# Per-head sums and their broadcast in the RWKV key norm and group norm, moved to row- and column-tiled matmuls, with the PSUM banks, constants and waits that go with it

A Trainium2 kernel in raw Bass, reviewed for correctness before it was run.

## The reference

~~~python
import math
import jax, jax.numpy as jnp
from jax import lax
import numpy as np
D_MODEL = 1024
BATCH = 1
SEQ = 256
DEPTH = 1
MIX_WIDTH = D_MODEL
HEAD_DIM = 64
RWKV_WIDTH = MIX_WIDTH // 2
RWKV_HEADS = RWKV_WIDTH // HEAD_DIM
MOBA_WIDTH = MIX_WIDTH - RWKV_WIDTH
MOBA_HEADS = MOBA_WIDTH // HEAD_DIM
DECAY_LORA = 64
ICLR_LORA = 64
GATE_LORA = 128
DECAY_SCALE = math.exp(-0.5)
GN_EPS = 64e-5
MOBA_BLOCK = 256
MOBA_TOPK = 3
MOBA_Q_CHUNK = 32
MEM_LEN = 256
XATTN_HEADS = 4
XATTN_HEAD_DIM = D_MODEL // XATTN_HEADS
D_FF = 4 * D_MODEL
NORM_EPS = 1e-6
RWKV_IN = 3 * RWKV_WIDTH + DECAY_LORA + ICLR_LORA + GATE_LORA
MOBA_IN = 3 * MOBA_WIDTH
IN_WIDTH = RWKV_IN + MOBA_IN
kernel_name = "hymba_rwkv7_moba_xattn_sqrelu"
def rms_norm(x, g):
    xf = x.astype(jnp.float32)
    y = xf * lax.rsqrt(jnp.mean(xf * xf, axis=-1, keepdims=True) + NORM_EPS)
    return y * g.astype(jnp.float32)
def rwkv7_time_mix(z, mu, w0, w_up, a0, a_up, g_up, k_k, k_a, r_k, ln_w, ln_b):
    z = z.astype(jnp.float32)
    B, T, _ = z.shape
    H, N = RWKV_HEADS, HEAD_DIM
    z_prev = jnp.pad(z, ((0, 0), (1, 0), (0, 0)))[:, :-1]
    z = z + (z_prev - z) * mu
    r, k, v, wd, ad, gd = jnp.split(
        z, [RWKV_WIDTH, 2 * RWKV_WIDTH, 3 * RWKV_WIDTH,
            3 * RWKV_WIDTH + DECAY_LORA, 3 * RWKV_WIDTH + DECAY_LORA + ICLR_LORA], axis=-1)
    decay = jnp.exp(-DECAY_SCALE * jax.nn.sigmoid(w0 + jnp.tanh(wd) @ w_up))
    a = jax.nn.sigmoid(a0 + ad @ a_up)
    g = jax.nn.sigmoid(gd) @ g_up
    kk = k * k_k
    k = k * (1.0 + (a - 1.0) * k_a)
    hd = lambda t: t.reshape(B, T, H, N)
    r, k, v, decay, a, kk = hd(r), hd(k), hd(v), hd(decay), hd(a), hd(kk)
    kk = kk / jnp.maximum(jnp.sqrt(jnp.sum(kk * kk, axis=-1, keepdims=True)), 1e-12)
    def step(S, inp):
        r_t, w_t, k_t, v_t, kk_t, a_t = inp
        sa = jnp.einsum('bhvk,bhk->bhv', S, -kk_t)
        S = (S * w_t[:, :, None, :] + sa[..., None] * (kk_t * a_t)[:, :, None, :]
             + v_t[..., None] * k_t[:, :, None, :])
        y = jnp.einsum('bhvk,bhk->bhv', S, r_t)
        return S, y
    tm = lambda t: jnp.swapaxes(t, 0, 1)
    S0 = jnp.zeros((B, H, N, N), jnp.float32)
    _, ys = lax.scan(step, S0, (tm(r), tm(decay), tm(k), tm(v), tm(kk), tm(a)))
    y = tm(ys)
    m = jnp.mean(y, axis=-1, keepdims=True)
    var = jnp.mean((y - m) ** 2, axis=-1, keepdims=True)
    y = ((y - m) * lax.rsqrt(var + GN_EPS)).reshape(B, T, RWKV_WIDTH) * ln_w + ln_b
    bonus = jnp.sum(r * k * r_k, axis=-1, keepdims=True) * v
    return (y + bonus.reshape(B, T, RWKV_WIDTH)) * g
def moba_attention(q, k, v):
    B, T, _ = q.shape
    H, D, BLK, QC = MOBA_HEADS, HEAD_DIM, MOBA_BLOCK, MOBA_Q_CHUNK
    Tp = ((T + BLK - 1) // BLK) * BLK
    nb = Tp // BLK
    nc = Tp // QC
    pad = lambda t: jnp.pad(t, ((0, 0), (0, Tp - T), (0, 0))).reshape(B, Tp, H, D).transpose(0, 2, 1, 3)
    q, k, v = pad(q), pad(k), pad(v)
    kb = k.reshape(B, H, nb, BLK, D)
    vb = v.reshape(B, H, nb, BLK, D)
    kmean = jnp.mean(kb.astype(jnp.float32), axis=3)
    gate = jnp.einsum('bhtd,bhnd->bhtn', q.astype(jnp.float32), kmean)
    own = jnp.arange(Tp) // BLK
    past = jnp.arange(nb)[None, :] < own[:, None]
    gate = jnp.where(past, gate, -jnp.inf)
    n_sel = min(MOBA_TOPK, nb)
    _, idx = lax.top_k(gate, n_sel)
    valid = idx < own[None, None, :, None]
    scale = HEAD_DIM ** -0.5
    chunk = lambda t: jnp.moveaxis(t.reshape(B, H, nc, QC, *t.shape[3:]), 2, 0)
    gather = jax.vmap(jax.vmap(lambda t, i: t[i]))
    def attend(args):
        c, q_c, idx_c, val_c = args
        q0 = c * QC
        ob = q0 // BLK
        k_own = lax.dynamic_index_in_dim(kb, ob, axis=2, keepdims=False)
        v_own = lax.dynamic_index_in_dim(vb, ob, axis=2, keepdims=False)
        k_sel = gather(kb, idx_c)
        v_sel = gather(vb, idx_c)
        s_sel = jnp.einsum('bhqd,bhqnkd->bhqnk', q_c, k_sel).astype(jnp.float32) * scale
        s_sel = jnp.where(val_c[..., None], s_sel, -jnp.inf).reshape(B, H, QC, n_sel * BLK)
        s_own = jnp.einsum('bhqd,bhkd->bhqk', q_c, k_own).astype(jnp.float32) * scale
        qpos = q0 + jnp.arange(QC)
        kpos = ob * BLK + jnp.arange(BLK)
        s_own = jnp.where(kpos[None, :] <= qpos[:, None], s_own, -jnp.inf)
        p = jax.nn.softmax(jnp.concatenate([s_sel, s_own], axis=-1), axis=-1)
        p_sel = p[..., :n_sel * BLK].reshape(B, H, QC, n_sel, BLK)
        p_own = p[..., n_sel * BLK:]
        return (jnp.einsum('bhqnk,bhqnkd->bhqd', p_sel, v_sel.astype(jnp.float32))
                + jnp.einsum('bhqk,bhkd->bhqd', p_own, v_own.astype(jnp.float32)))
    outs = lax.map(attend, (jnp.arange(nc), chunk(q), chunk(idx), chunk(valid)))
    out = jnp.moveaxis(outs, 0, 2).reshape(B, H, Tp, D)[:, :, :T]
    return out.transpose(0, 2, 1, 3).reshape(B, T, MOBA_WIDTH)
def memory_cross_attention(u, m, w_q, w_kv, w_o):
    B, T, _ = u.shape
    q = (u @ w_q).reshape(B, T, XATTN_HEADS, XATTN_HEAD_DIM)
    k, v = jnp.split(m @ w_kv, 2, axis=-1)
    k = k.reshape(B, MEM_LEN, XATTN_HEADS, XATTN_HEAD_DIM)
    v = v.reshape(B, MEM_LEN, XATTN_HEADS, XATTN_HEAD_DIM)
    s = jnp.einsum('bthd,bmhd->bhtm', q, k).astype(jnp.float32) * (XATTN_HEAD_DIM ** -0.5)
    p = jax.nn.softmax(s, axis=-1)
    o = jnp.einsum('bhtm,bmhd->bthd', p, v.astype(jnp.float32)).reshape(B, T, D_MODEL)
    return o @ w_o
def setup_inputs(seed: int = 0) -> dict:
    key = jax.random.key(seed)
    ks = jax.random.split(key, 26)
    L = DEPTH
    f32 = jnp.float32
    nrm = lambda k, shape, s: jax.random.normal(k, shape, f32) * s
    return {
        "x": nrm(ks[0], (BATCH, SEQ, D_MODEL), 1.0),
        "mem": nrm(ks[1], (BATCH, MEM_LEN, D_MODEL), 1.0),
        "norm_mix": 1.0 + nrm(ks[2], (L, D_MODEL), 0.02),
        "w_in": nrm(ks[3], (L, D_MODEL, IN_WIDTH), D_MODEL ** -0.5),
        "rwkv_mu": jax.random.uniform(ks[4], (L, RWKV_IN), f32),
        "rwkv_w0": jax.random.uniform(ks[5], (L, RWKV_WIDTH), f32, -3.0, 1.0),
        "rwkv_w_up": nrm(ks[6], (L, DECAY_LORA, RWKV_WIDTH), 0.1 * DECAY_LORA ** -0.5),
        "rwkv_a0": nrm(ks[7], (L, RWKV_WIDTH), 0.1),
        "rwkv_a_up": nrm(ks[8], (L, ICLR_LORA, RWKV_WIDTH), 0.1 * ICLR_LORA ** -0.5),
        "rwkv_g_up": nrm(ks[9], (L, GATE_LORA, RWKV_WIDTH), GATE_LORA ** -0.5),
        "rwkv_k_k": 0.85 + nrm(ks[10], (L, RWKV_WIDTH), 0.02),
        "rwkv_k_a": 1.0 + nrm(ks[11], (L, RWKV_WIDTH), 0.02),
        "rwkv_r_k": nrm(ks[12], (L, RWKV_HEADS, HEAD_DIM), 0.1),
        "rwkv_ln_w": 1.0 + nrm(ks[13], (L, RWKV_WIDTH), 0.02),
        "rwkv_ln_b": nrm(ks[14], (L, RWKV_WIDTH), 0.01),
        "w_mix_out": nrm(ks[15], (L, MIX_WIDTH, D_MODEL), MIX_WIDTH ** -0.5),
        "norm_xattn": 1.0 + nrm(ks[16], (L, D_MODEL), 0.02),
        "norm_mem": 1.0 + nrm(ks[17], (L, D_MODEL), 0.02),
        "w_xq": nrm(ks[18], (L, D_MODEL, D_MODEL), D_MODEL ** -0.5),
        "w_xkv": nrm(ks[19], (L, D_MODEL, 2 * D_MODEL), D_MODEL ** -0.5),
        "w_xo": nrm(ks[20], (L, D_MODEL, D_MODEL), D_MODEL ** -0.5),
        "norm_ffn": 1.0 + nrm(ks[21], (L, D_MODEL), 0.02),
        "w_ff1": nrm(ks[22], (L, D_MODEL, D_FF), D_MODEL ** -0.5),
        "w_ff2": nrm(ks[23], (L, D_FF, D_MODEL), D_FF ** -0.5),
        "norm_final": 1.0 + nrm(ks[24], (D_MODEL,), 0.02),
    }
def reference(x, mem, norm_mix, w_in, rwkv_mu, rwkv_w0, rwkv_w_up, rwkv_a0, rwkv_a_up,
              rwkv_g_up, rwkv_k_k, rwkv_k_a, rwkv_r_k, rwkv_ln_w, rwkv_ln_b, w_mix_out,
              norm_xattn, norm_mem, w_xq, w_xkv, w_xo, norm_ffn, w_ff1, w_ff2, norm_final):
    h = x.astype(jnp.float32)
    for l in range(DEPTH):
        u = rms_norm(h, norm_mix[l])
        z = u @ w_in[l]
        y_rwkv = rwkv7_time_mix(z[..., :RWKV_IN], rwkv_mu[l], rwkv_w0[l], rwkv_w_up[l],
                                rwkv_a0[l], rwkv_a_up[l], rwkv_g_up[l], rwkv_k_k[l],
                                rwkv_k_a[l], rwkv_r_k[l], rwkv_ln_w[l], rwkv_ln_b[l])
        q, k, v = jnp.split(z[..., RWKV_IN:], 3, axis=-1)
        y_moba = moba_attention(q, k, v)
        h = h + jnp.concatenate([y_rwkv, y_moba], axis=-1) @ w_mix_out[l]
        h = h + memory_cross_attention(rms_norm(h, norm_xattn[l]), rms_norm(mem, norm_mem[l]),
                                       w_xq[l], w_xkv[l], w_xo[l])
        a = jnp.square(jax.nn.relu(rms_norm(h, norm_ffn[l]) @ w_ff1[l]))
        h = h + a @ w_ff2[l]
    return rms_norm(h, norm_final).astype(x.dtype)
_drawn_inputs = setup_inputs
def setup_inputs(seed=0):
    import zlib
    import numpy as np
    out = dict(_drawn_inputs(seed))
    spreads = {}
    factors = {'norm_mix': 3.729,
     'rwkv_w_up': 8.0,
     'rwkv_a0': 3.055,
     'rwkv_a_up': 3.557,
     'rwkv_k_k': 200.0,
     'rwkv_k_a': 6.699,
     'rwkv_ln_w': 49.143,
     'rwkv_ln_b': 172.425,
     'norm_xattn': 8.0,
     'norm_mem': 8.0,
     'norm_ffn': 16.98,
     'norm_final': 23.547}
    for name, (base, spread) in spreads.items():
        noise = np.random.default_rng([zlib.crc32(name.encode()), seed]).standard_normal(out[name].shape)
        drawn = base * np.exp(spread * noise) if base else spread * noise
        out[name] = __import__('jax').numpy.asarray(drawn.astype(out[name].dtype))
    for name, factor in factors.items():
        out[name] = (out[name] * factor).astype(out[name].dtype)
    return out
~~~

## The kernel before

This version passed the check below.

Parts that the change does not touch are left out, as marked.

~~~python
import math
from contextlib import ExitStack
import concourse.bass as bass
from concourse import mybir
D, T, M = 1024, 256, 256
KT = D // 128
RW, NH, HD = 512, 8, 64
NP = RW // 128
CH, BLK = 32, 16
NCH = T // CH
NG, NU = 4, 16
DECAY = math.exp(-0.5)
GN_EPS, NORM_EPS = 64e-5, 1e-6
XH, XD = 4, 256
NF = 8
NT = T // 128
NRAW, NSPLIT = 3, 3
NEG = -1e30
PARAMS = [("norm_mix", 8), ("norm_mem", 8), ("norm_xattn", 8), ("norm_ffn", 8), ("norm_final", 8),
          ("rwkv_mu", 14), ("rwkv_w0", 4), ("rwkv_a0", 4), ("rwkv_k_k", 4), ("rwkv_k_a", 4),
          ("rwkv_r_k", 4), ("rwkv_ln_w", 4), ("rwkv_ln_b", 4)]
ROW = {}
for _n, _c in PARAMS:
    ROW[_n] = sum(c for _, c in ROW.values()), _c
NROW = sum(c for _, c in PARAMS)
# ... lines 26 to 43 left out
UNITS = units()
# ... lines 45 to 47 left out
OUTS = []
# ... lines 49 to 51 left out
OUT_OF_HALF = {_s: _o for _o, _x in enumerate(OUTS) for _s in range(_x[1], _x[2] + 1)}
FIRST = {_x[3]: _o for _o, _x in reversed(list(enumerate(OUTS)))}
KIND = {_x[3]: [_o for _o, _y in enumerate(OUTS) if _y[3] == _x[3]] for _x in OUTS}
LAST = {_x[3]: _o for _o, _x in enumerate(OUTS)}
QUARTERS = []
# ... lines 57 to 73 left out
BEGUN, DONE = {}, {}
# ... lines 75 to 77 left out
ENDS = {DONE[_x[2]]: _o for _o, _x in enumerate(OUTS)}
AFTER = {_q + 1: _o for _q, _o in ENDS.items()}
def nth(o):
    return sum(x[3] == OUTS[o][3] for x in OUTS[:o])
def build(nc, io, out):
    f32, f32r = mybir.dt.float32, mybir.dt.float32r
    ALU, ACT, AX = mybir.AluOpType, mybir.ActivationFunctionType, mybir.AxisListType
    ctx = ExitStack()
    with ctx:
        def sb(name, shape, dt=f32):
            return ctx.enter_context(nc.sbuf_tensor(name, shape, dt))
        def sem(name):
            return ctx.enter_context(nc.semaphore(name))
# ... lines 91 to 110 left out
        small = sb("small", [128, 16])
        s0 = sb("s0", [128, NP, T])
        s1 = sb("s1", [128, NP, T])
        s2 = sb("s2", [128, NP, T])
        s3 = sb("s3", [128, NP, T])
        s4 = sb("s4", [128, NP, T])
        AR = sb("AR", [128, NP, NT, 2, 128])
        btok = sb("btok", [128, NT, RW])
        U = sb("U", [128, 2 * NH, 128])
        X = sb("X", [128, 4, 512])
        neu = sb("neu", [128, 5, 4, 128])
        pend = sb("pend", [128, NP, NCH])
        par = sb("par", [128, NROW])
        onemu = sb("onemu", [128, 14])
        ident = sb("ident", [128, 128])
        ones = sb("ones", [128, 128])
        hblock = sb("hblock", [128, 128])
        masks = sb("masks", [128, 5, CH])
        causal = sb("causal", [128, 384])
        ind = sb("ind", [128, 2])
        side = sb("side", [128, 2])
        eye = sb("eye", [128, HD])
        eps = sb("eps", [128, 2])
        row_sum = sb("row_sum", [128, 4])
        one_k_a = sb("one_k_a", [128, NP])
        ktok, vtok = by_token(zT[:, 4:8, :]), by_token(zT[:, 0:4, :])
        prow = prob[:, 0, 0:128]
        stage = [xval, by_token(xkey[:, :, :])]
        reset = flat(X[:, :, :])[:, 0:NP * T]
        whole = flat(X[:, :, :])[:, 1024:1024 + 5 * 128].rearrange("p (m c) -> p m c", m=5)
        halves = flat(neu[:, 4, :, :])[:, 0:5 * 2 * CH].rearrange("p (m a t) -> p m a t", m=5, a=2)
        PHI = flat(X[:, :, :])[:, 0:6 * 256].rearrange("p (c h k) -> p c h k", c=6, h=NP)
        powers = [flat(neu[:, i, :, :]).rearrange("p (u t) -> p u t", u=NU) for i in range(5)]
        turned = flat(neu[:, 1, :, :]).rearrange("p (t s) -> p t s", t=BLK)
        low = flat(neu[:, 2, :, :])[:, 0:BLK * BLK].rearrange("p (t s) -> p t s", t=BLK)
        rank_one = flat(neu[:, 2, :, :])[:, BLK * BLK:2 * BLK * BLK]
        wide = [flat(neu[:, i, :, :]).rearrange("p (t s) -> p t s", t=BLK) for i in (0, 1)]
        sources = [flat(s3[:, :, :])[:, 0:512], flat(s3[:, :, :])[:, 512:1024], flat(s4[:, :, :])[:, 0:512], flat(s4[:, :, :])[:, 512:1024]]
        hsum = sb("hsum", [128, NT * NH])
        hwide = AR[:, 2:4, :, :, :].rearrange("p a n b t -> p (a n b t)")
        lora_up = flat(U[:, 0:4, :])
        gate_up = AR[:, 0, :, :, :].rearrange("p n a t -> p (n a t)")
        xqT = zT[:, 0:8, :]
        sq_out = neu[:, :, :, :].rearrange("p a b c -> p (a b c)")[:, 0:D]
        diagonal = [x.rearrange("p (n c) -> p n c", n=NT) for x in (prob[:, 1, 0:256], probT[:, 0, 0:256])]
        xprob, xprobT = flat(prob[:, :, :])[:, 0:512].rearrange("p (n c) -> p n c", n=NT), \
            flat(probT[:, :, :])[:, 0:512].rearrange("p (n c) -> p n c", n=NT)
        square, square_sum = s1[:, 0:2, :], s2[:, 0:2, :]
        h_tok, ostage = xval, by_token(xkey[:, :, :])
        gain_out, hid_sq = flat(s0[:, :, :]), flat(s3[:, :, :]).rearrange("p (n c) -> p n c", n=2)
        fin = sb("fin", [128, 10])
        r_sq, sq_sum, first_sum, root = fin[:, 0:2], fin[:, 2:6], fin[:, 6:8], fin[:, 8:10]
        bank = [ctx.enter_context(nc.psum_tensor(f"bank{i}", [128, 512], f32)) for i in range(8)]
# ... lines 164 to 223 left out
        def unit_of(g, j):
            return g // 2, 4 * (g % 2) + j
        def tokens_of(n):
            return slice(128 * n, 128 * n + 128)
        def source(c):
# ... lines 229 to 250 left out
        def _(sp):
# ... lines 252 to 277 left out
            for u in range(2, len(UNITS)):
# ... lines 279 to 281 left out
                if u == len(UNITS) - 8:
                    sp.wait_ge(dve_gate, 4)
                    sp.dma_start(gain_out, io["norm_final"].unsqueeze(0).to_broadcast([128, D])).then_inc(gain_in, 16)
            o = out.rearrange("b (n p) d -> p (b n) d", p=128)
            for n in range(NT):
                for j, done in enumerate((act_final, dve_final)):
                    c = slice(512 * j, 512 * j + 512)
                    sp.wait_ge(done, n + 1)
                    sp.dma_start(o[:, n, c], ostage[:, n, c]).then_inc(out_done, 16)
            sp.wait_ge(out_done, 64)
        @block.gpsimd
        def _(pool):
            n = [0]
            def link(ins):
                n[0] += 1
                ins.then_inc(pool_link, 1)
                pool.wait_ge(pool_link, n[0])
            def select(ap, pattern, base, cm, op=ALU.is_ge, fill=0.0):
                link(nc.gpsimd.affine_select(out=ap, in_=ap, compare_op=op, fill=fill, base=base,
                                             pattern=pattern, channel_multiplier=cm))
            link(nc.gpsimd.memset(ident[:, :], 0.0))
            select(ident[:, :], [[-1, 128]], 0, 1, ALU.not_equal, 1.0)
            nc.gpsimd.memset(eps[:, 0:1], NORM_EPS)
            nc.gpsimd.memset(ones[:, :], 1.0 / D).then_inc(pool_const, 1)
            for t, v in ((hblock, 1.0 / HD), (ind, 1.0),
                         (causal, 0.0)):
                nc.gpsimd.memset(t[:], v)
            nc.gpsimd.memset(reset, 1.0)
            nc.gpsimd.memset(whole[:, :, :], 1.0)
            link(nc.gpsimd.memset(eps[:, 1:2], GN_EPS))
            link(nc.gpsimd.memset(reset.rearrange("p (c t) -> p c t", t=CH)[:, :, 0:1], 0.0))
            hb = hblock[:, :].rearrange("p (b k) -> p b k", b=2)
            select(hb, [[-HD, 2], [0, HD]], 0, 1)
            select(hb, [[HD, 2], [0, HD]], HD - 1, -1)
            select(ind[:, :], [[-HD, 2]], 0, 1)
            select(ind[:, :], [[HD, 2]], HD - 1, -1)
            for part in range(4):
                m = whole[:, part, :]
                select(m, [[1, 128]], 0 if part % 2 else -1, -1)
                select(m.rearrange("p (c r) -> p c r", r=CH), [[-CH, 128 // CH], [0, CH]], 0, 1)
            m = whole[:, 4, :]
            select(m, [[1, 128]], -1, -1)
            mb = m.rearrange("p (c r) -> p c r", r=BLK)
            select(mb, [[-BLK, 128 // BLK], [0, BLK]], 0, 1)
            select(mb, [[BLK, 128 // BLK], [0, BLK]], BLK - 1, -1)
            link(nc.gpsimd.tensor_tensor(whole[:, 0, :], whole[:, 0, :], whole[:, 4, :], ALU.subtract))
            link(nc.gpsimd.tensor_tensor(halves.rearrange("p m a t -> p m (a t)"), whole[:, :, 0:2 * CH],
                                         whole[:, :, 2 * CH:4 * CH], ALU.add))
            link(nc.gpsimd.tensor_tensor(masks[:, :, :], halves[:, :, 0, :], halves[:, :, 1, :], ALU.add))
            nc.gpsimd.affine_select(out=causal[:, 0:128], in_=causal[:, 0:128], compare_op=ALU.is_ge, fill=NEG, base=0,
                                    pattern=[[-1, 128]], channel_multiplier=1)
            nc.gpsimd.affine_select(out=causal[:, 128:384], in_=causal[:, 128:384], compare_op=ALU.is_ge, fill=NEG, base=128,
                                    pattern=[[-1, 256]], channel_multiplier=1).then_inc(pool_const, 1)
            pool.wait_ge(dve_q, 4)
# ... lines 336 to 353 left out
        def _(pe):
# ... lines 355 to 487 left out
            def params(part):
                if part == 0:
                    pe.wait_ge(mix_in, 16)
                    turn_op(B[5][:, 0:8], prow[0:8, :], ident[0:8, 0:8]).then_inc(pe_params, 1)
                else:
                    pe.wait_ge(params_in, 16 * (len(PARAMS) - 1))
                    pe.wait_ge(dve_params, 1)
                    turn_op(B[5][:, 0:NROW], prow[0:NROW, :], ident[0:NROW, 0:NROW]).then_inc(pe_params, 1)
            def load(m, q):
                if m == 0:
# ... lines 498 to 512 left out
            def spread(m):
# ... lines 514 to 517 left out
                for n in range(NT):
                    last = mm(B[5][:, tokens_of(n)], ones[:, :], diagonal[m][:, n, :], start=True, stop=True)
                last.then_inc(pe_spread_rms, 1)
            def rms(i):
# ... lines 522 to 527 left out
                else:
                    pe.wait_ge(act_turn, XH)
                    for n in range(NT):
                        for a in range(2):
                            last = mm(B[5][:, n:n + 1], square_sum[:, a, tokens_of(n)], ones[:, 0:1],
                                      start=(a == 0), stop=(a == 1))
                last.then_inc(pe_square, 1)
            def lora():
                pe.wait_ge(lora_in, 32)
                pe.wait_ge(act_gates, 1)
                pe.wait_ge(dve_op, 4)
                pe.wait_ge(dve_copy, 4)
                for lo in (0, 64):
                    for p in range(NP):
                        last = mm(B[lo // 32 + p // 2][:, (p % 2) * T:(p % 2) * T + T],
                                  lora_up[lo:lo + 64, tokens_of(p)], zT[lo:lo + 64, 12, :], start=True, stop=True)
                last.then_inc(pe_lora, 1)
            def head_sums(src, signal):
                for n in range(NT):
                    for p in range(NP):
                        c = NH * n + 2 * p
                        last = mm(B[0][:, c:c + 2], src[:, p, tokens_of(n)], ind[:, :], start=True, stop=True)
                last.then_inc(signal, 1)
            def spread_heads(banks, signal):
                for p in range(NP):
                    for n in range(NT):
                        c = NH * n + 2 * p
                        o = (p % 2) * T + 128 * n
                        last = turn_op(B[banks[p // 2]][:, o:o + 128],
                                       hwide[:, HD * c:HD * c + 128], ident[:, :])
                last.then_inc(signal, 1)
            def by_pair(banks, lhs, rhs, signal):
                for p in range(NP):
                    last = mm(B[banks[p // 2]][:, (p % 2) * T:(p % 2) * T + T], lhs(p), rhs(p), start=True, stop=True)
                last.then_inc(signal, 1)
            def key_sums():
                pe.wait_ge(pool_const, 2)
                pe.wait_ge(act_kk, 1)
                pe.wait_ge(act_lora, 1)
                head_sums(s4, pe_kk)
            def keys(step):
                if step:
                    return
                pe.wait_ge(dve_kkinv, 1)
                spread_heads((1, 2), pe_spread)
            def tokens():
                pe.wait_ge(dve_tails, 1)
                pe.wait_ge(dve_kk_all, 1)
                for src, b in ((s0, 0), (s1, 2)):
                    for n in range(NT):
                        for p in range(NP):
                            last = turn_op(B[b + n][:, tokens_of(p)], src[:, p, tokens_of(n)], ident[:, :])
                last.then_inc(pe_btok, 1)
            def vtokens():
                pe.wait_ge(dve_shift, 7)
                pe.wait_ge(act_btok, 1)
                pe.wait_ge(dve_ktok, 1)
                for n in range(NT):
                    for p in range(NP):
                        last = turn_op(B[1 + n][:, tokens_of(p)], zT[:, 8 + p, tokens_of(n)], ident[:, :])
                last.then_inc(pe_vtok, 1)
            def bonus():
                pe.wait_ge(act_btok, 1)
                pe.wait_ge(dve_ktok, 1)
                pe.wait_ge(dve_reads, 1)
                by_pair((3, 0), lambda p: hblock[:, :], lambda p: s2[:, p, :], pe_bonus)
            def chunk(c):
                return slice(CH * c, CH * c + CH)
            def mats(n, p):
                if n == 0 and p == 0:
                    pe.wait_ge(act_vtok, 1)
                    pe.wait_ge(dve_bonus, 1)
                for i, src in enumerate((s3, s4)):
                    for c, e in ((c, e) for c in range(4) for e in range(2)):
                        r, o = slice(HD * e, HD * e + HD), 128 * p + 64 * i
# ... lines 603 to 691 left out
            def state(c):
                if c == 1:
                    pe.wait_ge(act_source, 2)
                else:
                    pe.wait_ge(dve_state, c - 1)
                for h in range(NH):
                    o = 64 * (h // 2)
                    last = mm(B[c % 2][rows(h), o:o + 64], PHI[rows(h), c - 1, h // 2, :], states(c - 1)[rows(h), o:o + 64],
                              start=True, stop=True)
                last.then_inc(pe_state, 1)
            def states_out():
                pe.wait_ge(dve_state, NCH - 2)
                for p in range(NP):
                    for c, h in ((c, h) for c in range(1, NCH) for h in (2 * p, 2 * p + 1)):
                        o = T * ((h // 2) % 2) + CH * c
                        last = mm(B[h // 4][rows(h), o:o + CH], states(c - 1)[rows(h), 64 * (h // 2):64 * (h // 2) + 64],
                                  s1[rows(h), h // 2, CH * c:CH * c + CH], start=True, stop=True)
                last.then_inc(pe_states_out, 1)
            def center():
                pe.wait_ge(dve_states_out, 1)
                by_pair((2, 3), lambda p: hblock[:, :], lambda p: s0[:, p, :], pe_mean)
            def deviation():
                pe.wait_ge(act_dev, 1)
                head_sums(s1, pe_var)
            def normalize():
                pe.wait_ge(dve_std, 1)
                spread_heads((1, 2), pe_norm)
            def gate():
                pe.wait_ge(gate_in, 16)
                by_pair((0, 3), lambda p: gate_up[:, tokens_of(p)], lambda p: zT[:, 13, :], pe_gate)
            def pair_scores(i):
                if i == 0:
                    pe.wait_ge(out_taken, FIRST["mq"] + 4)
                    pe.wait_ge(dve_op, 8)
                else:
                    pe.wait_ge(act_mix_v, i)
                    pe.wait_ge(dve_mix_v, i)
                for n, e in ((n, e) for n in range(NT) for e in range(2)):
                    r, keys = slice(HD * e, HD * e + HD), 128 * (n + 1)
                    last = mm(B[4 + e][:, 128 * n:128 * n + keys], mqk[r, i, tokens_of(n)], mqk[r, 4 + i, 0:keys],
                              start=True, stop=True)
                last.then_inc(pe_pair, 1)
            def pair_flip(i):
                pe.wait_ge(dve_weigh, i + 1)
                for e in range(2):
                    for k in range(3):
                        last = turn_op(B[4 + e][:, tokens_of(k)], prob[:, e, tokens_of(k)], ident[:, :])
                last.then_inc(pe_flip, 1)
            def pair_values(i):
# ... lines 741 to 743 left out
                for e in range(2):
                    mm(B[5][HD * e:HD * e + HD, 0:256], mval[:, 0, cols(2 * i + e)], probT[:, e, 0:256], start=True, stop=False)
                for e in range(2):
                    last = mm(B[5][HD * e:HD * e + HD, 128:256], mval[:, 1, cols(2 * i + e)], probT[:, e, 256:384],
                              start=False, stop=True)
                last.then_inc(pe_mix_v, 1)
            def scores(h):
# ... lines 751 to 932 left out
        def _(act):
# ... lines 934 to 996 left out
            def stats(m):
# ... lines 998 to 1009 left out
                r = row_sum[:, 2 * m:2 * m + 2]
                op(r, r, ACT.Sqrt, scale=1.0 / D, bias=eps[:, 0:1]).then_inc(act_root, 1)
            def rms(i):
                if i == 3:
# ... lines 1014 to 1016 left out
                act.wait_ge(out_taken, FIRST["mix"] + 4)
                op(rinv[:, 0, :], B[5][:, 0:T], ACT.Sqrt, bias=eps[:, 0:1]).then_inc(act_rms, 1)
            def gates():
                act.wait_ge(dve_shift, 1)
# ... lines 1021 to 1029 left out
            def decays():
                act.wait_ge(dve_sums, 1)
                op(s2[:, :, :], s1[:, :, :], ACT.Exp, scale=-DECAY)
                op(s0[:, :, :], s0[:, :, :], ACT.Exp, scale=-DECAY)
                op(s1[:, :, :], s1[:, :, :], ACT.Exp, scale=DECAY).then_inc(act_exp, 1)
            def key_sums():
                act.wait_ge(dve_shift, 3)
# ... lines 1037 to 1039 left out
            def key_norm():
                act.wait_ge(dve_kk, 1)
                op(hsum[:, :], hsum[:, :], ACT.Sqrt).then_inc(act_kkroot, 1)
            def factor():
                act.wait_ge(dve_A, 1)
# ... lines 1045 to 1066 left out
            def outq(part):
                act.wait_ge(pe_outq, 2)
                for c in ((0, 1), (2, 3))[part]:
                    if c >= 2:
                        act.wait_ge(dve_q, c - 1)
                    op(s0[:, :, :].rearrange("p a (n c t) -> p n a c t", n=NT, c=4)[:, :, :, c, :], by_side(B[c][:, 0:256]),
                       ACT.Copy).then_inc(act_out, 1)
            def source_out(b):
                act.wait_ge(pe_psi, 1)
                n = 512 if b < 3 else 256
                op(sources[b][:, 0:n], B[b][:, 0:n], ACT.Copy).then_inc(act_source, 1)
            def deviation():
                act.wait_ge(dve_center, 1)
                op(s1[:, :, :], s0[:, :, :], ACT.Square).then_inc(act_dev, 1)
            def deviation_root():
                act.wait_ge(pe_var, 1)
                op(hsum[:, :], B[0][:, 0:NT * NH], ACT.Sqrt, scale=1.0 / HD, bias=eps[:, 1:2]).then_inc(act_std, 1)
            def gate(b):
                act.wait_ge(dve_gate, b + 1)
                op(op_hi[0][:, 2 * b:2 * b + 2, :], s0[:, 2 * b:2 * b + 2, :], ACT.Copy).then_inc(act_gate, 1)
            def pair_scores(i):
                act.wait_ge(dve_pair, i + 1)
                for e, n in ((e, n) for e in range(2) for n in range(NT)):
                    p = prob[:, e, 128 * n:128 * n + 128 * (n + 1)]
                    last = op(p, p, ACT.Exp, bias=small[:, 2 * n + e:2 * n + e + 1],
                              accum_out=small[:, 4 + 2 * n + e:5 + 2 * n + e])
                last.then_inc(act_pair, 1)
            def pair_flip(i):
                act.wait_ge(pe_flip, i + 1)
# ... lines 1096 to 1101 left out
            def scores(h):
                act.wait_ge(dve_scores, h + 1)
                for n in range(NT):
                    p = xprob[:, n, :]
                    last = op(p, p, ACT.Exp, bias=small[:, n:n + 1],
                              accum_out=small[:, 2 + n:3 + n])
                last.then_inc(act_prob, 1)
# ... lines 1109 to 1118 left out
            def finish():
                for i, (n, j) in enumerate(((0, 0), (1, 0), (0, 1), (1, 1))):
# ... lines 1121 to 1129 left out
                    op(root[:, n:n + 1], sq_sum[:, i:i + 1], ACT.Sqrt, scale=1.0 / D,
                       bias=first_sum[:, n:n + 1]).then_inc(act_hroot, 1)
                    act.wait_ge(dve_hinv, n + 1)
                    act.wait_ge(dve_hgain, n + 1)
                    out_half = ostage[:, n, 0:512]
                    op(out_half, out_half, ACT.Copy, scale=root[:, n:n + 1]).then_inc(act_final, 1)
            load(0, 0)
            load(0, 1)
# ... lines 1138 to 1395 left out
        def _(dve):
# ... lines 1397 to 1414 left out
            def take(o):
                what, j = OUTS[o][3:5]
                if wide_of(OUTS[o][0]):
# ... lines 1418 to 1423 left out
                    ts(values_of[:, n, 512 * (j // 2):512 * (j // 2) + 512], dense_bank[o % 2][:, :],
                       row_sum[:, 2 * m + n:2 * m + n + 1], None, ALU.mult).then_inc(out_taken, 1)
                    return
                dve.wait_ge(dense_mm, OUTS[o][2] + 1)
                src = pair(dense_bank[o % 2][:, :])
                if what in ("mix", "xo"):
# ... lines 1430 to 1433 left out
                    dve.wait_ge(out_taken, o)
                    tt(h, src, h, ALU.add).then_inc(out_taken, 1)
                    return
                n = nth(o)
# ... lines 1438 to 1454 left out
                if o == 0:
                    tt(dst[:, 0, :], first_out[0], rinv[:, 0, :], ALU.mult)
                    tt(dst[:, 1, :], first_out[1], rinv[:, 0, :], ALU.mult).then_inc(out_taken, 1)
                    return
                tt(dst, src, rinv[:, r:r + 1, :].to_broadcast([128, 2, T]), ALU.mult).then_inc(out_taken, 1)
            def shift(n, j):
                dve.wait_ge(act_rest, n + 1)
# ... lines 1462 to 1479 left out
            def square(n):
# ... lines 1481 to 1483 left out
                x = tmp[:, n % 2, :]
                stt(out=hid_sq[:, n % 2, :], in0=x, scalar=0.0, in1=x, op0=ALU.max, op1=ALU.mult).then_inc(dve_square, 1)
            def hidden(n):
                dve.wait_ge(act_hidden, n + 1)
# ... lines 1488 to 1490 left out
            def params(part):
                dve.wait_ge(pe_params, part + 1)
                if part == 0:
                    cp(par[:, 0:8], B[5][:, 0:8]).then_inc(dve_params, 1)
                    return
                link(cp(par[:, 8:NROW], B[5][:, 8:NROW]))
                r = ROW["rwkv_mu"][0]
                ts(onemu[:, :], par[:, r:r + 14], -1.0, 1.0, ALU.mult, ALU.add)
                r = ROW["rwkv_k_a"][0]
                ts(one_k_a[:, :], par[:, r:r + NP], -1.0, 1.0, ALU.mult, ALU.add).then_inc(dve_params, 1)
                dve.wait_ge(dve_params, 2)
            def load(m, q):
# ... lines 1503 to 1513 left out
            def copies(half):
                for q in (2 * half, 2 * half + 1):
                    dve.wait_ge(act_op, q + 1)
                    cp(hT[:, 2 * q:2 * q + 2, :], pair(B[q][:, :])).then_inc(dve_copy, 1)
            def diagonal_of(m):
                dve.wait_ge(act_root, m + 1)
                r = row_sum[:, 2 * m:2 * m + 2]
                link(nc.vector.reciprocal(r, r))
                for n in range(NT):
                    last = ts(diagonal[m][:, n, :], ident[:, :], row_sum[:, 2 * m + n:2 * m + n + 1], float(D), ALU.mult, ALU.mult)
                last.then_inc(dve_diag, 1)
            def spread_copy(m):
                dve.wait_ge(pe_spread_rms, m + 1)
                cp(rinv[:, m, :], B[5][:, 0:T]).then_inc(dve_rms, 1)
            def rms(i):
                if i == 3:
                    dve.wait_ge(pe_square, 2)
                    link(ts(r_sq, B[5][:, 0:2], NORM_EPS, None, ALU.add))
                    nc.vector.reciprocal(r_sq, r_sq).then_inc(dve_rms, 1)
                    return
                dve.wait_ge(act_rms, i - 1)
                nc.vector.reciprocal(rinv[:, 0, :], rinv[:, 0, :]).then_inc(dve_rms, 1)
            def sums():
                dve.wait_ge(act_lora, 1)
                dve.wait_ge(pool_const, 2)
                link(nc.vector.tensor_tensor_scan(out=flat(s1[:, :, :]), data0=reset, data1=flat(s0[:, :, :]),
                                                  initial=0.0, op0=ALU.mult, op1=ALU.add))
                tt(s0[:, :, :], s1[:, :, :], s0[:, :, :], ALU.subtract).then_inc(dve_sums, 1)
            def widen(signal):
                link(nc.vector.reciprocal(hsum[:, :], hsum[:, :]))
                cp(hwide.rearrange("p (h k) -> p h k", k=HD),
                   hsum[:, :].unsqueeze(2).to_broadcast([128, NT * NH, HD])).then_inc(signal, 1)
            def key_norm():
                dve.wait_ge(pe_kk, 1)
                ts(hsum[:, :], B[0][:, 0:NT * NH], 1e-24, None, ALU.max).then_inc(dve_kk, 1)
            def key_root():
                dve.wait_ge(act_kkroot, 1)
                widen(dve_kkinv)
            def keys(step):
                kz, kk, rate, p_inv = flat(zT[:, 4:8, :]), flat(s4[:, :, :]), flat(s3[:, :, :]), flat(s1[:, :, :])
                q = lambda x: x[:, :, :].rearrange("p a (n t) -> p (a n) t", n=NT)
                if step == 0:
                    dve.wait_ge(pe_spread, 1)
                    for p in range(NP):
                        last = stt(out=s4[:, p, :], in0=zT[:, 4 + p, :], scalar=gain("rwkv_k_k", p),
                                   in1=B[1 + p // 2][:, (p % 2) * T:(p % 2) * T + T], op0=ALU.mult, op1=ALU.mult)
                    last.then_inc(dve_kk_all, 1)
                if step == 1:
                    dve.wait_ge(dve_kk_all, 1)
                    dve.wait_ge(act_exp, 1)
                    cp(pend[:, :, :], s2[:, :, CH - 1::CH])
                    stt(out=AR[:, :, :, 0, :].rearrange("p a n t -> p (a n) t"), in0=q(s4), scalar=-1.0,
                        in1=q(s0), op0=ALU.mult, op1=ALU.mult).then_inc(dve_A, 1)
                if step == 2:
                    dve.wait_ge(act_factor, 1)
                    link(tt(rate, kk, rate, ALU.mult))
                    tt(rate, rate, p_inv, ALU.mult).then_inc(dve_B, 1)
                if step == 3:
                    dve.wait_ge(dve_B, 1)
                    link(tt(kz, flat(s0[:, :, :]), kz, ALU.mult))
                    tt(kk, kz, p_inv, ALU.mult).then_inc(dve_keys, 1)
            def reads(step):
                if step == 0:
                    dve.wait_ge(dve_shift, 5)
                    q = lambda x: x.rearrange("p a (n t) -> p (a n) t", n=NT)
                    tt(AR[:, :, :, 1, :].rearrange("p a n t -> p (a n) t"), q(zT[:, 0:4, :]), q(s2[:, :, :]), ALU.mult)\
                        .then_inc(dve_R, 1)
                if step == 1:
                    dve.wait_ge(dve_keys, 1)
                    at_end = pend[:, :, :].rearrange("p a c -> p (a c)").unsqueeze(2).to_broadcast([128, NP * NCH, CH])
                    chunks = lambda x: x[:, :, :].rearrange("p a (c t) -> p (a c) t", t=CH)
                    tt(chunks(s0), chunks(s3), at_end, ALU.mult)
                    tt(chunks(s1), chunks(s4), at_end, ALU.mult).then_inc(dve_tails, 1)
                if step == 2:
# ... lines 1588 to 1598 left out
            def tokens():
                dve.wait_ge(pe_btok, 1)
                dve.wait_ge(dve_reads, 1)
                cp(ktok[:, 0, :], B[2][:, :])
                cp(ktok[:, 1, :], B[3][:, :]).then_inc(dve_ktok, 1)
            def mats(n):
                of_bank = powers[0].rearrange("p (n a e) t -> p n e a t", n=NT, e=2)
# ... lines 1606 to 1620 left out
            def blocks():
# ... lines 1622 to 1635 left out
                link(last)
                nc.vector.transpose(squares(powers[3]), wide[0].rearrange("p t (b u) -> p t b u", b=2)).then_inc(dve_blocks, 1)
                for b in range(2):
                    last = ts(wide[1][:, :, BLK * b:BLK * b + BLK], low, side[:, b:b + 1], None, ALU.mult)
                link(last)
                nc.vector.transpose(squares(powers[4]), wide[1].rearrange("p t (b u) -> p t b u", b=2)).then_inc(dve_blocks, 1)
            def inverse():
                dve.wait_ge(pe_join, 2)
                dve.wait_ge(dve_blocks, 2)
                tt(powers[4], by_unit(B[1][:, :]), powers[4], ALU.add).then_inc(dve_inverse, 1)
            def solve(g):
                dve.wait_ge(pe_solve, g + 1)
                cp(U[:, 4 * g:4 * g + 4, :], quad(B[g][:, :])).then_inc(dve_solve, 1)
            def outq(part):
                dve.wait_ge(pe_outq, 2)
# ... lines 1651 to 1656 left out
            def bonus_bias():
                dve.wait_ge(dve_bonus, 1)
                for p in range(NP):
                    ts(s2[:, p, :], s2[:, p, :], gain("rwkv_ln_b", p), None, ALU.add).then_inc(dve_ln_b, 1)
            def decay():
                dve.wait_ge(dve_side, 1)
# ... lines 1663 to 1680 left out
            def states_out():
                dve.wait_ge(pe_states_out, 1)
                for b in range(2):
                    y = s0[:, 2 * b:2 * b + 2, CH:T]
                    last = tt(y, pair(B[b][:, :])[:, :, CH:T], y, ALU.add)
                last.then_inc(dve_states_out, 1)
            def center():
                dve.wait_ge(dve_states_out, 1)
                dve.wait_ge(pe_mean, 1)
                for b in range(2):
                    y = s0[:, 2 * b:2 * b + 2, :]
                    last = stt(out=y, in0=pair(B[2 + b][:, :]), scalar=-1.0, in1=y, op0=ALU.mult, op1=ALU.add)
                last.then_inc(dve_center, 1)
            def deviation():
                dve.wait_ge(act_std, 1)
                widen(dve_std)
            def normalize():
                dve.wait_ge(pe_norm, 1)
                dve.wait_ge(dve_ln_b, NP)
                for p in range(NP):
                    last = stt(out=s0[:, p, :], in0=B[1 + p // 2][:, (p % 2) * T:(p % 2) * T + T],
                               scalar=gain("rwkv_ln_w", p), in1=s0[:, p, :], op0=ALU.mult, op1=ALU.mult)
                link(last)
                tt(s0[:, :, :], s0[:, :, :], s2[:, :, :], ALU.add).then_inc(dve_norm, 1)
            def gate(b):
                dve.wait_ge(dve_norm, 1)
                dve.wait_ge(pe_gate, 1)
                y = s0[:, 2 * b:2 * b + 2, :]
                tt(y, pair(B[(0, 3)[b]][:, :]), y, ALU.mult).then_inc(dve_gate, 1)
            def gate_lo(b):
                dve.wait_ge(act_gate, b + 1)
                tt(op_lo[0][:, 2 * b:2 * b + 2, :], s0[:, 2 * b:2 * b + 2, :],
                   op_hi[0][:, 2 * b:2 * b + 2, :].bitcast(f32), ALU.subtract).then_inc(dve_gate, 1)
            def pair_scores(i):
# ... lines 1715 to 1717 left out
                for e in range(2):
                    last = stt(out=prob[:, e, :], in0=B[4 + e][:, 0:384], scalar=HD ** -0.5, in1=causal[:, :],
                               op0=ALU.mult, op1=ALU.add)
                link(last)
                for n in range(NT):
                    last = nc.vector.reduce_max(small[:, 2 * n:2 * n + 2], prob[:, :, 128 * n:128 * n + 128 * (n + 1)], AX.X, negate=True)
                last.then_inc(dve_pair, 1)
            def pair_weigh(i):
                dve.wait_ge(act_pair, i + 1)
                link(nc.vector.reciprocal(small[:, 8:12], small[:, 4:8]))
                for e, n in ((e, n) for e in range(2) for n in range(NT)):
                    p = prob[:, e, 128 * n:128 * n + 128 * (n + 1)]
# ... lines 1730 to 1734 left out
            def scores(h):
# ... lines 1736 to 1738 left out
                link(ts(xprob, pair(B[4][:, :]), XD ** -0.5, None, ALU.mult))
                nc.vector.reduce_max(small[:, 0:2], xprob, AX.X, negate=True).then_inc(dve_scores, 1)
            def weigh(h):
                dve.wait_ge(act_prob, h + 1)
# ... lines 1743 to 1752 left out
            def finish():
# ... lines 1754 to 1756 left out
                for i, (n, j) in enumerate(((0, 0), (1, 0), (0, 1), (1, 1))):
# ... lines 1758 to 1764 left out
                    if j == 0:
                        dve.wait_ge(act_hsum, i + 1)
                        ts(first_sum[:, n:n + 1], sq_sum[:, i:i + 1], 1.0 / D, NORM_EPS, ALU.mult, ALU.add).then_inc(dve_hsum, 1)
                        continue
                    dve.wait_ge(act_hroot, n + 1)
                    nc.vector.reciprocal(root[:, n:n + 1], root[:, n:n + 1]).then_inc(dve_hinv, 1)
                    dve.wait_ge(dve_hinv, n + 1)
                    dve.wait_ge(dve_hgain, i + 1)
                    ts(ostage[:, n, c], ostage[:, n, c], root[:, n:n + 1], None, ALU.mult).then_inc(dve_final, 1)
            params(0)
            load(0, 0)
# ... lines 1776 to 2098 left out
INPUTS = ["x", "mem", "norm_mix", "w_in", "rwkv_mu", "rwkv_w0", "rwkv_w_up", "rwkv_a0", "rwkv_a_up", "rwkv_g_up",
          "rwkv_k_k", "rwkv_k_a", "rwkv_r_k", "rwkv_ln_w", "rwkv_ln_b", "w_mix_out", "norm_xattn", "norm_mem",
          "w_xq", "w_xkv", "w_xo", "norm_ffn", "w_ff1", "w_ff2", "norm_final"]
def kernel(**inputs):
# ... lines 2103 to 2107 left out
    for name in INPUTS:
        a = np.ascontiguousarray(inputs[name])
        arrays[f"in_{name}"] = a
        io[name] = nc.dram_tensor(f"in_{name}", a.shape, mybir.dt.from_np(a.dtype), kind="ExternalInput").ap()
    out = nc.dram_tensor("out", (1, T, D), mybir.dt.float32, kind="ExternalOutput").ap()
# ... lines 2113 to 2115 left out
~~~

## The change

Head sums now come out with the head on the partition and the token on the free axis: a 32-column indicator is the stationary operand, and each head pair lands in its own 32-partition quadrant of one bank. The inverse norms are then broadcast by four K=32 matmuls against a 0/1 selector, one row tile and one bank per pair. This replaces eight thin matmuls, a wide vector copy and eight transposes per norm. The LoRA matmuls are also interleaved so that the two 64-row halves of the array can overlap.

~~~diff
--- before.py
+++ after.py
@@ -126,9 +126,10 @@
         ones = sb("ones", [128, 128])
         hblock = sb("hblock", [128, 128])
         masks = sb("masks", [128, 5, CH])
         causal = sb("causal", [128, 384])
-        ind = sb("ind", [128, 2])
+        ind = sb("ind", [128, 32])
+        sel = sb("sel", [128, 128])
         side = sb("side", [128, 2])
         eye = sb("eye", [128, HD])
         eps = sb("eps", [128, 2])
         row_sum = sb("row_sum", [128, 4])
@@ -145,10 +146,9 @@
         low = flat(neu[:, 2, :, :])[:, 0:BLK * BLK].rearrange("p (t s) -> p t s", t=BLK)
         rank_one = flat(neu[:, 2, :, :])[:, BLK * BLK:2 * BLK * BLK]
         wide = [flat(neu[:, i, :, :]).rearrange("p (t s) -> p t s", t=BLK) for i in (0, 1)]
         sources = [flat(s3[:, :, :])[:, 0:512], flat(s3[:, :, :])[:, 512:1024], flat(s4[:, :, :])[:, 0:512], flat(s4[:, :, :])[:, 512:1024]]
-        hsum = sb("hsum", [128, NT * NH])
-        hwide = AR[:, 2:4, :, :, :].rearrange("p a n b t -> p (a n b t)")
+        hsum = sb("hsum", [128, T])
         lora_up = flat(U[:, 0:4, :])
         gate_up = AR[:, 0, :, :, :].rearrange("p n a t -> p (n a t)")
         xqT = zT[:, 0:8, :]
         sq_out = neu[:, :, :, :].rearrange("p a b c -> p (a b c)")[:, 0:D]
@@ -302,20 +302,23 @@
             link(nc.gpsimd.memset(ident[:, :], 0.0))
             select(ident[:, :], [[-1, 128]], 0, 1, ALU.not_equal, 1.0)
             nc.gpsimd.memset(eps[:, 0:1], NORM_EPS)
             nc.gpsimd.memset(ones[:, :], 1.0 / D).then_inc(pool_const, 1)
-            for t, v in ((hblock, 1.0 / HD), (ind, 1.0),
-                         (causal, 0.0)):
+            for t, v in ((hblock, 1.0 / HD), (ind, 0.0), (sel, 0.0), (causal, 0.0)):
                 nc.gpsimd.memset(t[:], v)
             nc.gpsimd.memset(reset, 1.0)
             nc.gpsimd.memset(whole[:, :, :], 1.0)
-            link(nc.gpsimd.memset(eps[:, 1:2], GN_EPS))
+            nc.gpsimd.memset(eps[:, 1:2], GN_EPS)
+            link(nc.gpsimd.memset(ind[:, 0:2], 1.0))
             link(nc.gpsimd.memset(reset.rearrange("p (c t) -> p c t", t=CH)[:, :, 0:1], 0.0))
             hb = hblock[:, :].rearrange("p (b k) -> p b k", b=2)
             select(hb, [[-HD, 2], [0, HD]], 0, 1)
             select(hb, [[HD, 2], [0, HD]], HD - 1, -1)
-            select(ind[:, :], [[-HD, 2]], 0, 1)
-            select(ind[:, :], [[HD, 2]], HD - 1, -1)
+            select(ind[:, 0:2], [[-HD, 2]], 0, 1)
+            select(ind[:, 0:2], [[HD, 2]], HD - 1, -1)
+            for p in range(NP):
+                select(sel[32 * p:32 * p + 32, :].rearrange("p (e k) -> p e k", e=2), [[-1, 2], [0, HD]], 0, 1,
+                       ALU.not_equal, 1.0)
             for part in range(4):
                 m = whole[:, part, :]
                 select(m, [[1, 128]], 0 if part % 2 else -1, -1)
                 select(m.rearrange("p (c r) -> p c r", r=CH), [[-CH, 128 // CH], [0, CH]], 0, 1)
@@ -536,26 +539,21 @@
                 pe.wait_ge(lora_in, 32)
                 pe.wait_ge(act_gates, 1)
                 pe.wait_ge(dve_op, 4)
                 pe.wait_ge(dve_copy, 4)
-                for lo in (0, 64):
-                    for p in range(NP):
+                for p in range(NP):
+                    for lo in (0, 64):
                         last = mm(B[lo // 32 + p // 2][:, (p % 2) * T:(p % 2) * T + T],
                                   lora_up[lo:lo + 64, tokens_of(p)], zT[lo:lo + 64, 12, :], start=True, stop=True)
                 last.then_inc(pe_lora, 1)
             def head_sums(src, signal):
-                for n in range(NT):
-                    for p in range(NP):
-                        c = NH * n + 2 * p
-                        last = mm(B[0][:, c:c + 2], src[:, p, tokens_of(n)], ind[:, :], start=True, stop=True)
+                for p in range(NP):
+                    last = mm(B[0][32 * p:32 * p + 32, 0:T], ind[:, :], src[:, p, :], start=True, stop=True)
                 last.then_inc(signal, 1)
-            def spread_heads(banks, signal):
+            def spread_heads(signal):
                 for p in range(NP):
-                    for n in range(NT):
-                        c = NH * n + 2 * p
-                        o = (p % 2) * T + 128 * n
-                        last = turn_op(B[banks[p // 2]][:, o:o + 128],
-                                       hwide[:, HD * c:HD * c + 128], ident[:, :])
+                    r = slice(32 * p, 32 * p + 32)
+                    last = mm(B[p][:, 0:T], sel[r, :], hsum[r, :], start=True, stop=True)
                 last.then_inc(signal, 1)
             def by_pair(banks, lhs, rhs, signal):
                 for p in range(NP):
                     last = mm(B[banks[p // 2]][:, (p % 2) * T:(p % 2) * T + T], lhs(p), rhs(p), start=True, stop=True)
@@ -568,9 +566,9 @@
             def keys(step):
                 if step:
                     return
                 pe.wait_ge(dve_kkinv, 1)
-                spread_heads((1, 2), pe_spread)
+                spread_heads(pe_spread)
             def tokens():
                 pe.wait_ge(dve_tails, 1)
                 pe.wait_ge(dve_kk_all, 1)
                 for src, b in ((s0, 0), (s1, 2)):
@@ -714,11 +712,12 @@
                 pe.wait_ge(act_dev, 1)
                 head_sums(s1, pe_var)
             def normalize():
                 pe.wait_ge(dve_std, 1)
-                spread_heads((1, 2), pe_norm)
+                spread_heads(pe_norm)
             def gate():
                 pe.wait_ge(gate_in, 16)
+                pe.wait_ge(dve_norm, 1)
                 by_pair((0, 3), lambda p: gate_up[:, tokens_of(p)], lambda p: zT[:, 13, :], pe_gate)
             def pair_scores(i):
                 if i == 0:
                     pe.wait_ge(out_taken, FIRST["mq"] + 4)
@@ -1079,9 +1078,9 @@
                 act.wait_ge(dve_center, 1)
                 op(s1[:, :, :], s0[:, :, :], ACT.Square).then_inc(act_dev, 1)
             def deviation_root():
                 act.wait_ge(pe_var, 1)
-                op(hsum[:, :], B[0][:, 0:NT * NH], ACT.Sqrt, scale=1.0 / HD, bias=eps[:, 1:2]).then_inc(act_std, 1)
+                op(hsum[:, :], B[0][:, 0:T], ACT.Sqrt, scale=1.0 / HD, bias=eps[:, 1:2]).then_inc(act_std, 1)
             def gate(b):
                 act.wait_ge(dve_gate, b + 1)
                 op(op_hi[0][:, 2 * b:2 * b + 2, :], s0[:, 2 * b:2 * b + 2, :], ACT.Copy).then_inc(act_gate, 1)
             def pair_scores(i):
@@ -1538,26 +1537,24 @@
                 dve.wait_ge(pool_const, 2)
                 link(nc.vector.tensor_tensor_scan(out=flat(s1[:, :, :]), data0=reset, data1=flat(s0[:, :, :]),
                                                   initial=0.0, op0=ALU.mult, op1=ALU.add))
                 tt(s0[:, :, :], s1[:, :, :], s0[:, :, :], ALU.subtract).then_inc(dve_sums, 1)
-            def widen(signal):
-                link(nc.vector.reciprocal(hsum[:, :], hsum[:, :]))
-                cp(hwide.rearrange("p (h k) -> p h k", k=HD),
-                   hsum[:, :].unsqueeze(2).to_broadcast([128, NT * NH, HD])).then_inc(signal, 1)
+            def invert(signal):
+                nc.vector.reciprocal(hsum[:, :], hsum[:, :]).then_inc(signal, 1)
             def key_norm():
                 dve.wait_ge(pe_kk, 1)
-                ts(hsum[:, :], B[0][:, 0:NT * NH], 1e-24, None, ALU.max).then_inc(dve_kk, 1)
+                ts(hsum[:, :], B[0][:, 0:T], 1e-24, None, ALU.max).then_inc(dve_kk, 1)
             def key_root():
                 dve.wait_ge(act_kkroot, 1)
-                widen(dve_kkinv)
+                invert(dve_kkinv)
             def keys(step):
                 kz, kk, rate, p_inv = flat(zT[:, 4:8, :]), flat(s4[:, :, :]), flat(s3[:, :, :]), flat(s1[:, :, :])
                 q = lambda x: x[:, :, :].rearrange("p a (n t) -> p (a n) t", n=NT)
                 if step == 0:
                     dve.wait_ge(pe_spread, 1)
                     for p in range(NP):
                         last = stt(out=s4[:, p, :], in0=zT[:, 4 + p, :], scalar=gain("rwkv_k_k", p),
-                                   in1=B[1 + p // 2][:, (p % 2) * T:(p % 2) * T + T], op0=ALU.mult, op1=ALU.mult)
+                                   in1=B[p][:, 0:T], op0=ALU.mult, op1=ALU.mult)
                     last.then_inc(dve_kk_all, 1)
                 if step == 1:
                     dve.wait_ge(dve_kk_all, 1)
                     dve.wait_ge(act_exp, 1)
@@ -1692,14 +1689,14 @@
                     last = stt(out=y, in0=pair(B[2 + b][:, :]), scalar=-1.0, in1=y, op0=ALU.mult, op1=ALU.add)
                 last.then_inc(dve_center, 1)
             def deviation():
                 dve.wait_ge(act_std, 1)
-                widen(dve_std)
+                invert(dve_std)
             def normalize():
                 dve.wait_ge(pe_norm, 1)
                 dve.wait_ge(dve_ln_b, NP)
                 for p in range(NP):
-                    last = stt(out=s0[:, p, :], in0=B[1 + p // 2][:, (p % 2) * T:(p % 2) * T + T],
+                    last = stt(out=s0[:, p, :], in0=B[p][:, 0:T],
                                scalar=gain("rwkv_ln_w", p), in1=s0[:, p, :], op0=ALU.mult, op1=ALU.mult)
                 link(last)
                 tt(s0[:, :, :], s0[:, :, :], s2[:, :, :], ALU.add).then_inc(dve_norm, 1)
             def gate(b):
~~~

## The check

The check is the build for the chip, then a run in the instruction-level simulator with its race detector on. The run must end, and the outputs must be finite and agree with the reference within bounds. The ways it can end:

A. it passes
B. a data race: two accesses to the same memory (SBUF, PSUM or DRAM) that nothing orders, a PSUM bank conflict among them
C. a semaphore race: a wait that different increments can meet, or an increment or clear that is not ordered with a wait and can change what the wait sees
D. deadlock or hang: instructions wait on each other for ever, whether the build finds the cycle, the simulator stops, or the run times out
E. NaN or inf turns up in an output or on the way
F. wrong values: finite, but they differ from the reference by more than the check allows
G. a read of memory that was never written or still holds another tile's data, or an access out of bounds
H. the build refuses the kernel: no space, an operand or instruction that the hardware rules do not allow, or a check of the builder such as low-precision accumulation
I. the chip stops the program with an error

## The review, before the run

**PSUM banks in the key norm.** `head_sums` writes `B[0][32p:32p+32, 0:T]`. The four pairs fill all 128 partitions, so `key_norm` reads no unwritten bytes. Each `start=True` clears only its own quadrant.

`spread_heads` now writes B[0] to B[3], where it used to write B[1] and B[2].
- B[0] is free by the chain pe_kk, dve_kk, act_kkroot, dve_kkinv.
- B[3] last held the LoRA result read by ScalarE. That read precedes `act_kkroot` in ScalarE order if the B[3] reads sit beside the B[2] reads, which the old version already needed.
- The next writer, `tokens`, waits `dve_kk_all`, posted after the DVE has read all four banks.

**PSUM banks in the group norm.** `states_out` used B[0] and B[1], and `center` used B[2] and B[3]. Both are drained before `act_dev`. `deviation_root` reads B[0] before `dve_std`, so the spread is safe.

`gate` overwrites B[0] and B[3], which `normalize` now reads. The new `pe.wait_ge(dve_norm, 1)` orders that.

**Deadlock.** In the old code `gate` waited only on `gate_in`. It therefore had to follow `normalize` on TensorE, or it would have raced on B[0]. The new wait hangs only if the DVE, ahead of its own `normalize`, waits for TensorE work issued after `gate`. The main sequences are not shown. Such an order would needlessly delay `normalize`, so it is unlikely.

**Row and column tiles.** The four spread matmuls use different row tiles and different banks. The Trainium skill's PSUM page warns against two row tiles writing one bank together, and this avoids it. The reordered LoRA loop keeps rows 0–63 in B[0]/B[1] and rows 64–127 in B[2]/B[3]. The final increment is still on the last-issued matmul. Start partition 96 is among the positions listed on the skill's TensorE page.

**Constants.** `sel` is zeroed, then `select` fills 1.0 where `part - e == 0`. This gives `sel[32p+e, 64e+k] = 1` provided the partition index counts from the slice start. An absolute index would leave pairs 1 to 3 at zero and give wrong values. Both constants complete before the second `pool_const` increment, which `key_sums` awaits.

**Least trusted place.** `(ind, 0.0)` is memset without a link, and `link(nc.gpsimd.memset(ind[:, 0:2], 1.0))` overwrites two of its columns with no wait between. This is write-after-write on one engine and the same partitions.
- Each Q7 core owns its partitions and takes instructions in order, so the later value stands.
- The kernel relies on in-order completion throughout: one increment covers earlier instructions. Under that rule the second write follows the first.
- ScalarE `decays` reads `s1` and later overwrites it with no wait, and the detector did not report that pair.
- The old link on `eps` did separate two writes to `reset`; the new link on `ind` still does. A stricter detector would report the `ind` pair.

The later `select` calls on `ind` and `sel` follow linked waits, so their read-after-write is ordered.

**Numerics.** Unused rows are exactly 0. The key path gives max 1e-24, root 1e-12, inverse 1e12, times a 0 in `sel`: finite and zero. The variance path gives 1/sqrt(GN_EPS) times 0. The sums are mathematically unchanged.

**`hsum` reuse.** TensorE reads it for the keys. ScalarE rewrites it only after `pe_var`, which is later in TensorE order.

**Shapes and space.** `[128,32]` against `[128,256]` gives `[32,256]`. `[32,128]` against `[32,256]` gives `[128,256]`. Each DVE `stt` has one PSUM input. `hsum`, `ind` and `sel` add about 1.6 KB per partition. The full SBUF total is not visible.

Chances: A 58, B 19, C 1, D 6, E 1, F 6, G 2, H 6, I 1.

Forecast: A

## The result

The version failed with a data race.

~~~text
RaceCondition: Single-core race (core 0)
WRITE(ind) without proper synchronization with prior op WRITE(ind) which is Pool instruction #11, but this WRITE is only synchronized with Pool instructions through #7.
Prior Instruction I-282 :  PL Memset out=[dt.float32@ind_set:[[32, 128], [1, 32]]] mode=Const constant=0 
Current Instruction I-288 :  PL Memset out=[dt.float32@ind_set:[[32, 128], [1, 2]]] mode=Const constant=1065353216  update:S[pool_link]++1
~~~

## The repair

A later version passed the same check. Against the failing version:

~~~diff
--- before.py
+++ after.py
@@ -301,20 +301,20 @@
                                              pattern=pattern, channel_multiplier=cm))
             link(nc.gpsimd.memset(ident[:, :], 0.0))
             select(ident[:, :], [[-1, 128]], 0, 1, ALU.not_equal, 1.0)
             nc.gpsimd.memset(eps[:, 0:1], NORM_EPS)
             nc.gpsimd.memset(ones[:, :], 1.0 / D).then_inc(pool_const, 1)
             for t, v in ((hblock, 1.0 / HD), (ind, 0.0), (sel, 0.0), (causal, 0.0)):
                 nc.gpsimd.memset(t[:], v)
             nc.gpsimd.memset(reset, 1.0)
             nc.gpsimd.memset(whole[:, :, :], 1.0)
-            nc.gpsimd.memset(eps[:, 1:2], GN_EPS)
-            link(nc.gpsimd.memset(ind[:, 0:2], 1.0))
+            link(nc.gpsimd.memset(eps[:, 1:2], GN_EPS))
+            nc.gpsimd.memset(ind[:, 0:2], 1.0)
             link(nc.gpsimd.memset(reset.rearrange("p (c t) -> p c t", t=CH)[:, :, 0:1], 0.0))
             hb = hblock[:, :].rearrange("p (b k) -> p b k", b=2)
             select(hb, [[-HD, 2], [0, HD]], 0, 1)
             select(hb, [[HD, 2], [0, HD]], HD - 1, -1)
             select(ind[:, 0:2], [[-HD, 2]], 0, 1)
             select(ind[:, 0:2], [[HD, 2]], HD - 1, -1)
             for p in range(NP):
                 select(sel[32 * p:32 * p + 32, :].rearrange("p (e k) -> p e k", e=2), [[-1, 2], [0, HD]], 0, 1,
                        ALU.not_equal, 1.0)
~~~

## Why

**The fault.** The change makes `ind` 32 columns wide and builds it with two writes. The first is in the memset loop, `for t, v in ((hblock, 1.0 / HD), (ind, 0.0), (sel, 0.0), (causal, 0.0)):`. The second is `link(nc.gpsimd.memset(ind[:, 0:2], 1.0))`. Both write columns 0 and 1 on all partitions, and no wait stands between them.

`link` does not order the instruction it wraps against earlier ones. It issues `ins.then_inc(pool_link, 1)` and then `pool.wait_ge(pool_link, n[0])`, so the wait comes after the wrapped instruction. It protects only what follows.

**The count.** The last Pool wait before both writes is the one after `select(ident[:, :], ...)`, where `pool_link` is 2. From there the Pool instructions are:

- `eps[:, 0:1]`
- `ones`
- `hblock`
- `ind` to 0.0 (second trip of the loop)
- `sel`
- `causal`
- `reset`
- `whole`
- `eps[:, 1:2]`
- `ind[:, 0:2]` to 1.0

The tool calls the earlier write of `ind` Pool instruction #11. `eps`, `ones` and `hblock` are then #8 to #10, and "through #7" is the point of that last wait. The names agree too: the `ind` zeroing is I-282, and five memsets (`sel` to `eps[:, 1:2]`) lie between it and I-288. I-288 writes two columns of constant 1065353216, the bits of 1.0, and carries `S[pool_link]++1`, which is the link.

Before the change `ind` was memset once, to 1.0 over its two columns. There was no second memset of it to order.

**The repair.** It swaps which memset carries the link. `link(nc.gpsimd.memset(eps[:, 1:2], GN_EPS))` now comes first, and `nc.gpsimd.memset(ind[:, 0:2], 1.0)` follows its wait. The zeroing of `ind` precedes the `eps` memset on the same engine. The version before the change, which passed, had this `eps` link as the only wait between the two memsets of `reset`. The checker therefore lets the increment of a later Pool memset, once waited for, cover earlier Pool memsets.

Dropping the link around the second `ind` write costs nothing. The next line, `link(nc.gpsimd.memset(reset.rearrange(...)...))`, is still followed by a wait, and the `select(ind[:, 0:2], ...)` calls come after it. The number of links is unchanged. The repair adds a real ordering and does not silence the check. By the same reading, the link on the `eps` memset is what ends the race and removing the link from the `ind` write was not needed for that; a form that keeps both links was not run.

Nothing else differs, and the later version passed. The new `dve_norm` wait in `gate`, the partition-offset `select` on `sel`, the four spread banks and the SBUF space are therefore sound as far as this check goes.

**Not settled.** What the first seven Pool instructions are is not shown in full. Whether the failing order would have given wrong numbers in a run without the detector was not run.

## On a chip

Probably only the checker objects. The Trainium skill's pages on GPSIMD and TensorE say that core k serves the same 16 partitions in every instruction and that each Q7 is strict FIFO, and the stale-data warning concerns partitions that a different core wrote. No page states outright that two unsynchronised writes by one core land in order; if they did not, `ind` would lose its ones and the head sums would be wrong.

## The review in hindsight

The review found the exact pair and named it least trusted, then talked itself out of B. The wrong step was: "The kernel relies on in-order completion throughout: one increment covers earlier instructions. Under that rule the second write follows the first." That rule says what a wait covers once it is met, and there is no wait between these two writes.

The support offered, "ScalarE `decays` reads `s1` and later overwrites it with no wait", is a write after a read, both on ScalarE. It does not show that the detector accepts a Pool write over a Pool write.

Better evidence was at hand. The passing version had the same pattern on `reset`: a full memset, then a memset of its `[:, :, 0:1]` columns, with `link(nc.gpsimd.memset(eps[:, 1:2], GN_EPS))` between. The review noticed that this link "did separate two writes to `reset`". Every overlapping Pool pair in that constant block had a linked wait between; the new `ind` pair was the only exception.

## What to carry to other kernels

When a constant that was filled once becomes a fill followed by a partial overwrite, treat it as a new write-after-write pair and look for a wait between the two, even on one engine. A helper that increments and then waits orders what comes after the wrapped instruction, so a link on the second write does not order the pair. Look for one on the first write or on a compute instruction between the two; the latter relies on a later increment covering the engine's earlier writes, which the checker accepted here. The second write still needs a wait or an explicit drain between it and whatever reads it; as in the repair here, the wait may be on a later memset of the same engine. Where neighbouring code already puts a wait between such pairs, take that as a strong sign of what the checker enforces.
